# A change to a kernel

A Trainium2 kernel in raw Bass. Each change is traced through the code before it is run; then its result is given, and at the end why.

## The inputs

From the reference program:

~~~python
D_MODEL = 1024
BATCH = 1
SEQ = 256
DEPTH = 1
CHUNK = 64
EPS = 1e-6
MLA_HEADS = D_MODEL // 128
MLA_NOPE = 64
MLA_ROPE = 32
MLA_V = 64
Q_LORA = D_MODEL // 4
KV_LORA = D_MODEL // 8
ROPE_THETA = 10000.0
Q_BLOCK = 128
CA_HEADS = D_MODEL // 128
CA_DIM = 64
CA_LEFT = 8
CA_BAND = (CA_LEFT + 1) * CHUNK
REL_MAX = 256
REL_SIZE = CHUNK + REL_MAX
MIX_WIDTH = MLA_HEADS * MLA_V + CA_HEADS * CA_DIM
IN_WIDTH = Q_LORA + KV_LORA + MLA_ROPE + 3 * CA_HEADS * CA_DIM
N_EXPERTS = 32
TOP_K = 4
D_EXPERT = D_MODEL
SWIGLU_LIMIT = 7.0
SWIGLU_ALPHA = 1.702
ROW_BLOCK = 256
kernel_name = 'hybrid_mla_chunkattn_moe'
_drawn_inputs = setup_inputs
def setup_inputs(seed: int = 0) -> dict:
    key = jax.random.key(seed)
    ks = jax.random.split(key, 24)
    L, D, E, F = DEPTH, D_MODEL, N_EXPERTS, D_EXPERT
    nrm = lambda k, shape, s: jax.random.normal(k, shape, jnp.float32) * s
    gain = lambda k, shape: 1.0 + 0.02 * jax.random.normal(k, shape, jnp.float32)
    return {
        'x': nrm(ks[0], (BATCH, SEQ, D), 1.0),
        'c': nrm(ks[1], (BATCH, D), 1.0),
        'w_ada': nrm(ks[2], (L, D, 6 * D), D ** -0.5),
        'b_ada': nrm(ks[3], (L, 6 * D), 0.02),
        'g_pre_mix': gain(ks[4], (L, D)),
        'g_post_mix': gain(ks[5], (L, D)),
        'g_pre_ffn': gain(ks[6], (L, D)),
        'g_post_ffn': gain(ks[7], (L, D)),
        'w_in': nrm(ks[8], (L, D, IN_WIDTH), D ** -0.5),
        'g_q': gain(ks[9], (L, Q_LORA)),
        'w_qb': nrm(ks[10], (L, Q_LORA, MLA_HEADS * (MLA_NOPE + MLA_ROPE)), Q_LORA ** -0.5),
        'g_kv': gain(ks[11], (L, KV_LORA)),
        'w_kvb': nrm(ks[12], (L, KV_LORA, MLA_HEADS * (MLA_NOPE + MLA_V)), KV_LORA ** -0.5),
        'rel_bias': nrm(ks[13], (L, CA_HEADS, REL_SIZE), 0.5),
        'w_o': nrm(ks[14], (L, MIX_WIDTH, D), MIX_WIDTH ** -0.5),
        'w_router': nrm(ks[15], (L, D, E), D ** -0.5),
        'b_router': nrm(ks[16], (L, E), 0.01),
        'w_gu': nrm(ks[17], (L, E, D, 2 * F), D ** -0.5),
        'b_gu': nrm(ks[18], (L, E, 2 * F), 0.02),
        'w_down': nrm(ks[19], (L, E, F, D), F ** -0.5),
        'b_down': nrm(ks[20], (L, E, D), 0.02),
    }
def setup_inputs(seed=0):
    import zlib
    import numpy as np
    out = dict(_drawn_inputs(seed))
    spreads = {}
    factors = {'g_post_ffn': 6.283, 'g_q': 3.543, 'b_gu': 6.095, 'b_down': 8.0}
    for name, (base, spread) in spreads.items():
        noise = np.random.default_rng([zlib.crc32(name.encode()), seed]).standard_normal(out[name].shape)
        drawn = base * np.exp(spread * noise) if base else spread * noise
        out[name] = __import__('jax').numpy.asarray(drawn.astype(out[name].dtype))
    for name, factor in factors.items():
        out[name] = (out[name] * factor).astype(out[name].dtype)
    return out
~~~

## The kernel

This version passes the check below. Parts that the changes do not touch are left out, as marked.

~~~python
from contextlib import ExitStack
import numpy as np
import concourse.bass as bass
from concourse import mybir
ALU = mybir.AluOpType
ACT = mybir.ActivationFunctionType
AX = mybir.AxisListType
F32 = mybir.dt.float32
BF16 = mybir.dt.bfloat16
I32 = mybir.dt.int32
U32 = mybir.dt.uint32
P = 128
D = 1024
KC = D // P
SEQ = 256
TH = SEQ // P
CHUNK = 64
EPS = 1e-6
HEADS = 8
NOPE, ROPE, VD = 64, 32, 64
QK = NOPE + ROPE
HALF = ROPE // 2
QL, KVL = D // 4, D // 8
ZA = QL + KVL + ROPE
CAW = HEADS * 64
E = 32
F = D
TOPK = 4
LIMIT, ALPHA = 7.0, 1.702
NEG = -1e30
SLOT = 64
MAXBLK = SEQ // SLOT
JOBS = 64
UNIT = 4096
ARENA = 21600
UNITS = 6
RING = 9
TURN = 3
GU_UNITS = 4
SH1, SC1, GT1, SH2, SC2, GT2 = range(6)
GAINED = [SC1, GT1, SC2, GT2]
QW = D // 4
C_ID, C_MASK, C_IOTA, C_TRI, C_ROPE, C_TRIE, C_SEL3, C_J, C_EPS, C_END = np.cumsum(
    [0, P, 2 * P, SEQ, P, 2 * 2 * HALF, E + 1, E, 1, 1]).tolist()
SC_BANK = [0, 1, 6]
GROUPS = []
for mixer in range(2):
# ... lines 48 to 51 left out
def shape_constants():
    c = np.zeros((P, C_END), np.float32)
    p = np.arange(P)
    c[:, C_ID:C_ID + P] = np.eye(P)
    c[:CHUNK, C_MASK + P + CHUNK:C_MASK + 2 * P] = NEG
    c[:, C_IOTA:C_IOTA + SEQ] = np.arange(SEQ)
    c[:, C_TRI:C_TRI + P] = p[:, None] < p[None, :]
    inv = np.float32(10000.0) ** (-np.arange(HALF, dtype=np.float32) / np.float32(HALF))
    ang = np.arange(SEQ, dtype=np.float32)[:, None] * inv[None, :].astype(np.float32)
    for t in range(TH):
# ... lines 62 to 64 left out
    c[:3 * E, C_SEL3:C_SEL3 + E] = np.tile(np.eye(E), (3, 1))
# ... lines 66 to 68 left out
def build(nc, x, c, w_ada, b_ada, g_pre_mix, g_post_mix, g_pre_ffn, g_post_ffn, w_in, g_q, w_qb,
          g_kv, w_kvb, rel_bias, w_o, w_router, b_router, w_gu, b_gu, w_down, b_down, consts, out):
    ctx = ExitStack()
    with ctx:
        def sb(name, shape, dt=F32):
            return ctx.enter_context(nc.sbuf_tensor(name, shape, dt))
        def sem(name):
            return ctx.enter_context(nc.semaphore(name))
# ... lines 77 to 81 left out
        cst = sb("cst", [P, C_END])
# ... lines 83 to 85 left out
        b3 = sb("b3", [3 * E, 2 * F], BF16)
        small = sb("small", [P, 136])
        ident = cst[:, C_ID:C_ID + P]
        iota = cst[:, C_IOTA:C_IOTA + SEQ]
        tri = cst[:, C_TRI:C_TRI + P]
        eps = cst[:, C_EPS:C_EPS + 1]
        at = [0]
        def take(shape, dt=F32, start=None):
            n = int(np.prod(shape[1:]))
            w = n if dt != BF16 else (n + 1) // 2
            s = at[0] if start is None else start
            if start is None:
                at[0] += w
                assert at[0] <= ARENA, at[0]
            v = arena[0:shape[0], s:s + w]
            if dt != F32:
                v = v.bitcast(dt)
            if len(shape) == 3:
                v = v.rearrange("p (a b) -> p a b", a=shape[1])
            if len(shape) == 4:
                v = v.rearrange("p (a b c) -> p a b c", a=shape[1], b=shape[2])
            return v
# ... lines 108 to 139 left out
        bd = mod[0:E, 0:4, :].rearrange("p v n -> p (v n)")
        wr = gain[:, 0, :].rearrange("p (k e) -> p k e", k=KC)
        GT = gain[0:E, 1, :]
        at[0] = (RING - UNITS) * UNIT
        base_hb = at[0]
        hb = take([P, TH, 3, D], BF16)
        bc_gt2 = take([P, D])
        xgT = take([P, KC * SLOT])
        gm = take([P, 512])
        sg = take([P, 512])
        up1 = take([P, 512])
        act_b = take([P, 512])
        actT = take([P, 512])
        y_sb = take([P, 512])
        sel = take([P, TH, SLOT], BF16)
        selG = take([P, TH, 2, SLOT])
        selGT = take([P, SEQ])
        bsel = take([3 * E, SLOT], BF16)
        lg = take([P, TH, E])
        top = take([P, TH, 8])
        topi = take([P, TH, 8], U32)
        topf = take([P, TH, 8])
        gates = take([P, TH, 8])
        M = take([P, TH, E])
        G = take([P, TH, E])
        posm = take([P, TH, E])
        oh = take([P, TH, E])
        brt = take([P, E])
        nbc = take([E, 4])
        jt = take([JOBS, 72])
        tab = take([1, 256], I32)
        out_sb = take([P, TH, D], start=base_hb)
        T_J, T_NB, T_E, T_B = 0, E + 1, 2 * E + 1, 2 * E + 1 + JOBS
        cc, ecc, rcc = small[:, 0:8], small[:, 8:16], small[:, 16:24]
        cols = small[:, 24:40]
# ... lines 175 to 182 left out
        ps = ctx.enter_context(nc.psum_tensor("ps", [P, 8, 512], F32))
        L = {n: sem("in_" + n) for n in (
# ... lines 185 to 188 left out
        S = {n: sem(n) for n in (
# ... lines 190 to 192 left out
            "b3_ok", "sc_ps", "sc_sb", "max_ok", "exp_ok", "pT_ps", "pT_act", "pT_dve", "pv_ps", "o_ok", "oT_ps", "oT_act",
            "oT_dve", "bc_ps", "bc_sb", "wo_ps", "o_rms", "x1_ok", "x1_sq", "x1_rms", "h2_ok", "h2T_ps", "h2T_sb", "hb_ok", "hb_sub", "rows_clear",
            "lg_ps", "g_exp", "gate_ok", "G_ok", "cnt_ps", "nb_ok", "end_ps", "je_ok", "row_ps", "tab_ok", "pos_ok", "GT_ps",
            "GT_sb", "sum_clear", "chain_v", "chain_a", "chain_p",
            "sel_ok", "selG_ok", "gath_ps", "xg_ok", "gate_ps", "up_ok", "comb_ps", "selT_ps", "selT_sb", "gm_ok", "sig_ok", "act_ok",
            "actT_ps", "actT_sb", "y_sb", "f_rms", "res_ok", "stored")}
        arrived = [sem(f"unit_arrived{u}") for u in range(RING)]
        used = [sem(f"unit_used{u}") for u in range(UNITS)]
# ... lines 201 to 207 left out
        def ada_w(u):
            return ring[:, u:u + 2, :].rearrange("p a b -> p (a b)").rearrange("p (j n) -> p j n", j=KC)
# ... lines 210 to 215 left out
        w_om = ring[:, 4:6, :].rearrange("p a b -> p (a b)").rearrange("p (k n) -> p k n", k=KC)
        def place(m, u):
            return (UNITS * m + u) % RING
        def arrival(turn, m, u):
            return 16 * (UNITS * TURN // RING * turn + (UNITS * m + u) // RING + 1)
        def weights(m, u):
            return ring[:, place(m, u), :].rearrange("p (k n) -> p k n", k=2 if u < GU_UNITS else 4)
        def load(sp, e, m, u):
            if u < GU_UNITS:
                src = gu_v[bass.ds(e, 1), :, 2 * u:2 * u + 2, :]
            else:
                src = dn_v[bass.ds(e, 1), :, 4 * (u - GU_UNITS):4 * (u - GU_UNITS) + 4, :]
            sp.dma_start(weights(m, u), src.rearrange("a p k n -> p (a k) n")).then_inc(arrived[place(m, u)], 16)
        block = ctx.enter_context(nc.Block())
        @block.sync
        def _(sp):
            def ada(v):
                for half in (slice(0, KC // 2), slice(KC // 2, KC)):
                    sp.dma_start(ada_w(ada_at[v])[:, half, :],
                                 ada_v[:, half, v * D:(v + 1) * D]).then_inc(L[ada_in[v]][half.start // 4], 16)
# ... lines 236 to 288 left out
            def follow(e, m):
                jobs_done = sp.value_load(tab[0:1, bass.ds(T_J + 1 + e, 1)], min_val=1, max_val=JOBS)
                for u in range(UNITS):
                    ahead, nu = divmod(u + RING, UNITS)
                    if isinstance(e, int) and e + ahead >= E:
                        break
                    sp.wait_ge(used[u], jobs_done)
                    load(sp, e + ahead, (m + ahead) % TURN, nu)
# ... lines 297 to 305 left out
        def _(pool):
            chain = [0]
            def link(ins):
                chain[0] += 1
                ins.then_inc(S["chain_p"], 1)
                pool.wait_ge(S["chain_p"], chain[0])
            link(nc.gpsimd.memset(mod[:, :, :], 0.0))
            link(nc.gpsimd.memset(gain[:, :, :], 0.0))
            nc.gpsimd.memset(small[:, 131:132], 0.0).then_inc(S["rows_clear"], 1)
            pool.wait_ge(S["rows_clear"], 1)
            link(nc.gpsimd.memset(bias[0:CHUNK, :, 0:CHUNK], NEG))
            nc.gpsimd.memset(ones, 1.0).then_inc(S["ones_ok"], 1)
            pool.wait_ge(S["ones_ok"], 1)
            pool.wait_ge(L["bgu"], 48)
            r = b_gu_f
            link(nc.gpsimd.tensor_copy(b3[:, :], r))
            for first in (E, 2 * E):
                for i in range(first // E, 3):
                    rows = slice(i * E, (i + 1) * E)
                    link(nc.gpsimd.tensor_tensor(r[rows, :], r[rows, :], b3[rows, :], ALU.subtract))
                    link(nc.gpsimd.tensor_copy(b3[rows, :], r[rows, :]))
            nc.gpsimd.memset(small[:, 129:130], 0.0).then_inc(S["b3_ok"], 1)
            pool.wait_ge(S["mod_ok"], 6)
            pool.dma_start(wr, w_router[0].rearrange("(k p) n -> p k n", p=P)).then_inc(L["wr"], 16)
            pool.dma_start(brt, b_router.partition_broadcast(P)[:, 0, :]).then_inc(L["wr"], 16)
            pool.wait_ge(S["bc_ps"], 4)
            pool.dma_start(bd, b_down[0]).then_inc(L["bd"], 16)
            for t in range(TH):
                for i in range(2):
                    pool.wait_ge(S["hb_ok"], 3 * t + i + 1)
                    if i == 0:
                        pool.wait_ge(S["h2T_ps"], t + 1)
                    nc.gpsimd.tensor_tensor(h2[:, t, :], h2[:, t, :], hb[:, t, i, :],
                                            ALU.subtract).then_inc(S["hb_sub"], 1)
        @block.tensor
        def _(pe):
            mm = nc.tensor.matmul
            def transposes(blocks, dst):
                for i, (src, m) in enumerate(blocks):
                    last = nc.tensor.transpose(dst[0:m, i * P:(i + 1) * P], src, ident)
                return last
            def ada(v, bank, col, rows=range(KC)):
                w = ada_w(ada_at[v])
                for j in rows:
                    if j % 4 == 0 or j == rows[0]:
                        pe.wait_ge(L[ada_in[v]][j // 4], 16)
                    for g in range(4):
                        last = mm(ps[32 * g:32 * g + 32, bank, col:col + QW], silu_c[:, j, :],
                                  w[:, j, g * QW:(g + 1) * QW], start=(j == 0), stop=(j == KC - 1))
                if rows[-1] == KC - 1:
                    last.then_inc(S["ada_ps"], 1)
            def spread(v, bank):
                for g in range(4):
                    last = mm(ps[:, bank + g // 2, (g % 2) * QW:(g % 2 + 1) * QW],
                              ident[:, 32 * g:32 * g + 1].to_broadcast([P, P]), mod[:, v, :],
                              start=True, stop=True)
                last.then_inc(S["bc_ps"], 1)
# ... lines 363 to 440 left out
            def scores(i):
                mixer, b, heads = GROUPS[i]
                K = (b + 1) * P
# ... lines 444 to 456 left out
            def transposed(i):
                pe.wait_ge(S["exp_ok"], i + 1)
                if i >= 2:
                    pe.wait_ge(S["pT_act" if i % 2 == 0 else "pT_dve"], i // 2)
                transposes([(p_sb[:, i % 3, j * P:(j + 1) * P], P) for j in range(4)],
                           ps[:, 2 + i % 2, :]).then_inc(S["pT_ps"], 1)
# ... lines 463 to 524 left out
            mm(ps[:, 1, 2 * E:3 * E], ones.to_broadcast([P, P]), M[:, 0, :], start=False,
               stop=True).then_inc(S["cnt_ps"], 1)
            for t in range(TH):
                last = nc.tensor.transpose(ps[0:E, 2, t * P:(t + 1) * P], G[:, t, :], ident)
            last.then_inc(S["GT_ps"], 1)
            pe.wait_ge(S["nb_ok"], 1)
            nb = nbc[:, 0:1]
            trie = cst[0:E, C_TRIE:C_TRIE + E + 1]
            mm(ps[0:JOBS, 3, 0:E], nb.to_broadcast([E, JOBS]), trie[:, 1:E + 1], start=True, stop=True)
            mm(ps[0:JOBS, 3, E:2 * E], nb.to_broadcast([E, JOBS]), ident[0:E, 0:E], start=True,
               stop=True).then_inc(S["end_ps"], 1)
            pe.wait_ge(S["je_ok"], 1)
            mm(ps[0:1, 4, T_J:T_J + E + 1], nb, trie, start=True, stop=True)
            mm(ps[0:1, 4, T_NB:T_NB + E], nb, ident[0:E, 0:E], start=True, stop=True)
            mm(ps[0:1, 4, T_E:T_E + JOBS], jt[:, 64:65], ident[0:JOBS, 0:JOBS], start=True, stop=True)
            mm(ps[0:1, 4, T_B:T_B + JOBS], jt[:, 65:66], ident[0:JOBS, 0:JOBS], start=True,
               stop=True).then_inc(S["row_ps"], 1)
            GATE, UP, Y, TR = 4, 5, 6, 7
            def gather():
                for k in range(KC):
                    n = 0
                    for t in range(TH):
                        for i in range(3):
                            last = mm(ps[:, GATE, k * SLOT:(k + 1) * SLOT], hb[:, t, i, k * P:(k + 1) * P],
                                      sel[:, t, :], start=(n == 0), stop=(n == 5))
                            n += 1
                last.then_inc(S["gath_ps"], 1)
            def combine(done=None):
                for t in range(TH):
                    for n in range(2):
                        last = mm(ps[:, 2 * t + n, :], selGT[64 * n:64 * n + 64, t * P:(t + 1) * P],
                                  y_sb[64 * n:64 * n + 64, :], start=False, stop=True, skip_group_check=True)
                    if done is not None:
                        last.then_inc(done, 1)
            pe.wait_ge(S["hb_ok"], 3 * TH)
            pe.wait_ge(S["b3_ok"], 1)
            pe.wait_ge(S["tab_ok"], 1)
            pe.wait_ge(S["sel_ok"], 1)
            gather()
            def bias_down():
                pe.wait_ge(S["GT_sb"], 1)
                pe.wait_ge(L["bd"], 16)
                for t in range(TH):
                    for n in range(2):
                        mm(ps[:, 2 * t + n, :], GT[:, t * P:(t + 1) * P], bd[:, n * 512:(n + 1) * 512],
                           start=False, stop=True, skip_group_check=True)
            def expert(turn, m):
                e = turn * TURN + m
                blocks = pe.value_load(tab[0:1, bass.ds(T_NB + e, 1)], min_val=1, max_val=MAXBLK)
                before = pe.value_load(tab[0:1, bass.ds(T_J + e, 1)], min_val=0, max_val=JOBS)
                with pe.Fori(0, blocks) as blk:
                    job = pe.snap(before + blk)
                    pe.wait_ge(S["xg_ok"], job + 1)
                    for bank in range(2):
                        for g in range(2):
                            mm(ps[64 * g:64 * g + 64, GATE + bank, :], bsel,
                               b3[:, bank * F + 512 * g:bank * F + 512 * g + 512], start=True, stop=False)
                    for u in range(GU_UNITS):
                        pe.wait_ge(arrived[place(m, u)], arrival(turn, m, u))
                        last_unit = u == GU_UNITS - 1
                        seq = ([(bank, k) for bank in range(2) for k in range(2)] if last_unit else
                               [(bank, k) for k in range(2) for bank in range(2)])
                        for bank, k in seq:
                            kk = 2 * u + k
                            for g in range(2):
                                last = mm(ps[64 * g:64 * g + 64, GATE + bank, :], xgT[:, kk * SLOT:(kk + 1) * SLOT],
                                          weights(m, u)[:, k, bank * F + 512 * g:bank * F + 512 * g + 512],
                                          start=False, stop=(kk == KC - 1))
                            if last_unit and (bank, k) == (0, 1):
                                last.then_inc(S["gate_ps"], 1)
                        last.then_inc(used[u], 1)
                    pe.wait_ge(S["y_sb"], job + 1)
                    pe.wait_ge(S["sum_clear"], 1)
                    pe.wait_ge(S["selT_sb"], job + 1)
                    combine()
                    pe.wait_ge(S["selG_ok"], job + 1)
                    for t in range(TH):
                        last = nc.tensor.transpose(ps[:, Y, t * P:(t + 1) * P],
                                                   selG[:, t, :, :].rearrange("p a s -> p (a s)"), ident)
                    last.then_inc(S["selT_ps"], 1)
                    pe.wait_ge(S["act_ok"], job + 1)
                    transposes([(act_b[:, j * P:(j + 1) * P], P) for j in range(4)],
                               ps[:, TR, :]).then_inc(S["actT_ps"], 1)
                    pe.wait_ge(S["sel_ok"], job + 2)
                    gather()
                    pe.wait_ge(S["actT_sb"], job + 1)
                    pe.wait_ge(S["selT_sb"], job + 2)
                    for d in range(2):
                        pe.wait_ge(arrived[place(m, GU_UNITS + d)], arrival(turn, m, GU_UNITS + d))
                        for j in range(4):
                            for n in range(2):
                                last = mm(ps[64 * n:64 * n + 64, Y, :], actT[:, j * P + 64 * d:j * P + 64 * d + 64],
                                          weights(m, GU_UNITS + d)[:, j, 512 * n:512 * n + 512],
                                          start=(d == 0 and j == 0), stop=(d == 1 and j == 3))
                        last.then_inc(used[GU_UNITS + d], 1)
            with pe.Fori(0, E // TURN) as turn:
                for m in range(TURN):
                    expert(turn, m)
            for m in range(E % TURN):
                expert(E // TURN, m)
                if m == 0:
                    bias_down()
            total = pe.value_load(tab[0:1, T_J + E:T_J + E + 1], min_val=E, max_val=JOBS)
            pe.wait_ge(S["y_sb"], total + 1)
            combine(S["comb_ps"])
        @block.scalar
        def _(act):
            a = nc.scalar.activation
            chain = [0]
            def link(ins):
                chain[0] += 1
                ins.then_inc(S["chain_a"], 1)
                act.wait_ge(S["chain_a"], chain[0])
            act.dma_start(gq_col, g_q[0].rearrange("(k p) -> p k", p=P)).then_inc(L["gcol"], 16)
            act.dma_start(gkv_col, g_kv[0].rearrange("(k p) -> p k", p=P)).then_inc(L["gcol"], 16)
# ... lines 640 to 642 left out
            for t in range(TH):
                link(a(xn[:, t, :], xs[:, t, :], ACT.Square, accum_out=ssq[:, t:t + 1]))
            act.wait_ge(L["cst"], 16)
            a(rms[:, 0:2], ssq[:, 0:2], ACT.Sqrt, bias=eps, scale=1.0 / D).then_inc(S["x_rms"], 1)
            act.wait_ge(S["col_ok"], 1)
# ... lines 648 to 691 left out
            def exps(i):
                mixer, b, heads = GROUPS[i]
                K = (b + 1) * P
                act.wait_ge(S["max_ok"], i + 1)
                if i >= 3:
                    act.wait_ge(S["pT_ps"], i - 2)
                for n, h in enumerate(heads):
                    r = (2 * mixer + b) * HEADS + h
                    last = a(p_sb[:, i % 3, n * K:(n + 1) * K], s_sb[:, i % 3, n * K:(n + 1) * K], ACT.Exp,
                             bias=nmax[:, 4 * (i % 3) + n:4 * (i % 3) + n + 1], accum_out=rsum[:, r:r + 1])
                last.then_inc(S["exp_ok"], 1)
# ... lines 703 to 715 left out
            def row(i):
                act.wait_ge(S["bc_ps"], i + 1)
                b, dst = 2 * (i % 2), bc[i] if i < 3 else bc_gt2
                nc.scalar.copy(dst.rearrange("p (n c) -> p n c", n=2), ps[:, b:b + 2, :]).then_inc(S["bc_sb"], 1)
# ... lines 720 to 771 left out
        def _(dve):
            v = nc.vector
            chain = [0]
            def link(ins):
                chain[0] += 1
                ins.then_inc(S["chain_v"], 1)
                dve.wait_ge(S["chain_v"], chain[0])
# ... lines 779 to 788 left out
            def mod_row(i, vec, bank, col):
                dve.wait_ge(S["ada_ps"], i + 1)
                if i == 0:
                    dve.wait_ge(L["bada"], 16)
                    dve.wait_ge(L["gain"], 64)
                first = v.tensor_tensor(mod[:, vec, :], ps[:, bank, col:col + QW], mod[:, vec, :], ALU.add)
                if vec in GAINED:
                    link(first)
                    plus = 1.0 if vec in (SC1, SC2) else 0.0
                    first = v.scalar_tensor_tensor(mod[:, vec, :], mod[:, vec, :], plus,
                                                   gain[:, GAINED.index(vec), :], ALU.add, ALU.mult)
                first.then_inc(S["mod_ok"], 1)
# ... lines 801 to 820 left out
            def rotate(x1, x2, shape, t, tmp):
                cs = cst[:, C_ROPE + 2 * HALF * t:C_ROPE + 2 * HALF * t + HALF]
                sn = cst[:, C_ROPE + 2 * HALF * t + HALF:C_ROPE + 2 * HALF * (t + 1)]
                if len(shape) == 3:
                    cs, sn = cs.unsqueeze(1).to_broadcast(shape), sn.unsqueeze(1).to_broadcast(shape)
                v.tensor_tensor(tmp[0], x1, cs, ALU.mult)
                v.tensor_tensor(tmp[1], x2, sn, ALU.mult)
                v.tensor_tensor(tmp[2], x2, cs, ALU.mult)
                link(v.tensor_tensor(tmp[3], x1, sn, ALU.mult))
                v.tensor_tensor(x1, tmp[0], tmp[1], ALU.subtract)
                return v.tensor_tensor(x2, tmp[2], tmp[3], ALU.add)
# ... lines 832 to 905 left out
            for t in range(TH):
# ... lines 907 to 916 left out
                link(v.scalar_tensor_tensor(h2[:, t, :], xs[:, t, :], rstd[:, 2 + t:3 + t], bc[2],
                                            ALU.mult, ALU.mult))
                v.tensor_tensor(h2[:, t, :], h2[:, t, :], bc[1], ALU.add).then_inc(S["h2_ok"], 1)
            dve.wait_ge(S["lg_ps"], 1)
            dve.wait_ge(L["wr"], 32)
# ... lines 922 to 925 left out
            link(last)
            v.tensor_scalar(nb_neg, top[:, :, 0], -1.0, None, ALU.mult).then_inc(S["gate_ok"], 1)
            for t in range(TH):
                last = v.max_index(topi[:, t, :], top[:, t, :], lg[:, t, :])
# ... lines 930 to 947 left out
                        link(last)
            last.then_inc(S["G_ok"], 1)
            dve.wait_ge(S["cnt_ps"], 1)
            cnt = ps[0:E, 1, 0:1]
            for i in range(1, MAXBLK):
                last = v.tensor_scalar(nbc[:, i:i + 1], cnt, float(SLOT * i), None, ALU.is_gt)
            link(last)
            link(v.tensor_tensor(nbc[:, 1:2], nbc[:, 1:2], nbc[:, 2:3], ALU.add))
            v.scalar_tensor_tensor(nbc[:, 0:1], nbc[:, 1:2], 1.0, nbc[:, 3:4], ALU.add, ALU.add).then_inc(S["nb_ok"], 1)
            link(v.scalar_tensor_tensor(posm, ps[:, 1, E:3 * E].rearrange("p (t e) -> p t e", t=TH), 1.0, M,
                                        ALU.add, ALU.mult))
            v.tensor_scalar(posm, posm, -1.0, None, ALU.add).then_inc(S["pos_ok"], 1)
            dve.wait_ge(S["GT_ps"], 1)
            v.tensor_copy(GT, ps[0:E, 2, 0:SEQ]).then_inc(S["GT_sb"], 1)
            dve.wait_ge(S["end_ps"], 1)
            link(v.tensor_scalar(jt[:, 0:E], ps[0:JOBS, 3, 0:E], cst[0:JOBS, C_J:C_J + 1], None, ALU.is_le))
            link(v.tensor_tensor(jt[:, E:2 * E], jt[:, 0:E], ps[0:JOBS, 3, E:2 * E], ALU.mult))
            link(v.tensor_reduce(jt[:, 64:66], jt[:, 0:2 * E].rearrange("p (a e) -> p a e", a=2), AX.X, ALU.add))
            v.tensor_scalar(jt[:, 64:65], jt[:, 64:65], float(E - 1), None, ALU.min)
            link(v.tensor_tensor(jt[:, 65:66], cst[0:JOBS, C_J:C_J + 1], jt[:, 65:66], ALU.subtract))
            v.tensor_scalar(jt[:, 65:66], jt[:, 65:66], float(MAXBLK - 1), float(SLOT), ALU.min,
                            ALU.mult).then_inc(S["je_ok"], 1)
            dve.wait_ge(S["row_ps"], 1)
            v.tensor_copy(tab[:, 0:T_B + JOBS], ps[0:1, 4, 0:T_B + JOBS]).then_inc(S["tab_ok"], 1)
            dve.wait_ge(S["tab_ok"], 1)
            dve.wait_ge(S["pos_ok"], 1)
            def expert_and_slots(job):
                ex = dve.value_load(tab[0:1, bass.ds(T_E + job, 1)], min_val=0, max_val=E - 1)
                first = dve.value_load(tab[0:1, bass.ds(T_B + job, 1)], min_val=0, max_val=SEQ - SLOT)
                return ex, cst[:, bass.ds(C_IOTA + first, SLOT)]
            def select_tokens(ex, slots):
                v.tensor_copy(bsel, cst[0:3 * E, bass.ds(C_SEL3 + ex, 1)].to_broadcast([3 * E, SLOT]))
                for t in range(TH):
                    last = v.tensor_scalar(sel[:, t, :], slots, posm[:, t, bass.ds(ex, 1)], None, ALU.is_equal)
                last.then_inc(S["sel_ok"], 1)
            def select_gates(ex, slots):
                for t in range(TH):
                    last = v.tensor_scalar(selG[:, t, :, :], slots.unsqueeze(1).to_broadcast([P, 2, SLOT]),
                                           posm[:, t, bass.ds(ex, 1)], G[:, t, bass.ds(ex, 1)], ALU.is_equal, ALU.mult)
                last.then_inc(S["selG_ok"], 1)
            ex, slots = expert_and_slots(0)
            select_tokens(ex, slots)
            select_gates(ex, slots)
            v.memset(y_sb, 0.0).then_inc(S["y_sb"], 1)
            v.memset(selGT, 0.0).then_inc(S["selT_sb"], 1)
            v.memset(ps[:, 0:4, :], 0.0).then_inc(S["sum_clear"], 1)
            total = dve.value_load(tab[0:1, T_J + E:T_J + E + 1], min_val=E, max_val=JOBS)
            with dve.Fori(0, total) as job:
                ex, slots = expert_and_slots(job + 1)
                dve.wait_ge(S["gate_ps"], job + 1)
                v.tensor_scalar(gm, ps[:, 4, :], LIMIT, None, ALU.min).then_inc(S["gm_ok"], 1)
                select_tokens(ex, slots)
                dve.wait_ge(S["sig_ok"], job + 1)
                v.tensor_tensor(gm, gm, sg, ALU.mult)
                dve.wait_ge(used[GU_UNITS - 1], job + 1)
                v.tensor_scalar(up1, ps[:, 5, :], LIMIT, -LIMIT, ALU.min, ALU.max).then_inc(S["up_ok"], 1)
                dve.wait_ge(S["up_ok"], job + 1)
                v.scalar_tensor_tensor(act_b, up1, 1.0, gm, ALU.add, ALU.mult).then_inc(S["act_ok"], 1)
                dve.wait_ge(S["actT_ps"], job + 1)
                v.tensor_copy(actT, ps[:, 7, :]).then_inc(S["actT_sb"], 1)
                select_gates(ex, slots)
            for t in range(TH):
                dve.wait_ge(S["f_rms"], t + 1)
                link(v.reciprocal(rstd[:, t:t + 1], rms[:, t:t + 1]))
                link(v.scalar_tensor_tensor(out_sb[:, t, :].rearrange("p (n c) -> p n c", n=2),
                                            ps[:, 2 * t:2 * t + 2, :], rstd[:, t:t + 1],
                                            bc_gt2.rearrange("p (n c) -> p n c", n=2), ALU.mult, ALU.mult))
                v.tensor_tensor(out_sb[:, t, :], out_sb[:, t, :], xs[:, t, :], ALU.add).then_inc(S["res_ok"], 1)
_INS = ['x', 'c', 'w_ada', 'b_ada', 'g_pre_mix', 'g_post_mix', 'g_pre_ffn', 'g_post_ffn', 'w_in', 'g_q', 'w_qb',
        'g_kv', 'w_kvb', 'rel_bias', 'w_o', 'w_router', 'b_router', 'w_gu', 'b_gu', 'w_down', 'b_down']
_OUTS = [((1, SEQ, D), 'float32')]
def kernel(**inputs):
# ... lines 1020 to 1025 left out
    for name in _INS + ['consts']:
        a = shape_constants() if name == 'consts' else _np.ascontiguousarray(inputs[name])
        arrays[f"in_{name}_dram"] = a
        args.append(nc.dram_tensor(f"in_{name}_dram", a.shape, _mybir.dt.from_np(a.dtype), kind="ExternalInput").ap())
    for i, (shape, dtype) in enumerate(_OUTS):
        dt = _mybir.dt.from_np(_np.dtype(dtype))
        args.append(nc.dram_tensor(f"out_{i}_dram", shape, dt, kind="ExternalOutput").ap())
# ... lines 1033 to 1037 left out
~~~

## The check

Each version is built for the chip and then run in the instruction-level simulator with its race detector on. The run must end, and the outputs must be finite and agree with the reference within bounds. A version can fail by a data race, a semaphore race, a deadlock, NaN or inf, wrong values, a read of memory that it has not written, or a refusal by the build. The simulator fills memory that was never written with NaN and refuses most reads of bytes that still belong to an earlier tile. The race detector takes semaphore waits and drains, with what follows from them, as order. Queue order serves between TensorE's matmuls and transposes, except in the row-tile case below; on another engine it does not order a compute instruction's write after an earlier compute instruction's read, whatever the distance. It also counts as data races, when nothing orders them, two engines on one PSUM bank and 32-partition quadrant, reads included; two matmuls from different row tiles of one tiling mode into one bank and quadrant; and two Pool instructions in which different Q7 cores both read or both write the same 16 partitions, the cores being counted from each operand's start partition. A wait on an engine's compute instruction covers its earlier compute instructions. Most reads of SBUF or PSUM bytes last written under another tensor's name are refused, padding included.

## Change 1, to the kernel above

~~~diff
--- before.py
+++ after.py
@@ -29,10 +29,11 @@
 LIMIT, ALPHA = 7.0, 1.702
 NEG = -1e30
 SLOT = 64
+FEW = SLOT // 2
 MAXBLK = SEQ // SLOT
 JOBS = 64
 UNIT = 4096
-ARENA = 21600
+ARENA = 21300
 UNITS = 6
 RING = 9
 TURN = 3
@@ -40,8 +41,8 @@
 SH1, SC1, GT1, SH2, SC2, GT2 = range(6)
 GAINED = [SC1, GT1, SC2, GT2]
 QW = D // 4
-C_ID, C_MASK, C_IOTA, C_TRI, C_ROPE, C_TRIE, C_SEL3, C_J, C_EPS, C_END = np.cumsum(
-    [0, P, 2 * P, SEQ, P, 2 * 2 * HALF, E + 1, E, 1, 1]).tolist()
+C_ID, C_MASK, C_IOTA, C_FEW, C_TRI, C_ROPE, C_TRIE, C_SEL3, C_J, C_EPS, C_END = np.cumsum(
+    [0, P, 2 * P, SEQ, SEQ, P, 2 * 2 * HALF, E + 1, E, 1, 1]).tolist()
 SC_BANK = [0, 1, 6]
 GROUPS = []
 for mixer in range(2):
@@ -55,6 +56,7 @@
     c[:, C_ID:C_ID + P] = np.eye(P)
     c[:CHUNK, C_MASK + P + CHUNK:C_MASK + 2 * P] = NEG
     c[:, C_IOTA:C_IOTA + SEQ] = np.arange(SEQ)
+    c[:, C_FEW:C_FEW + SEQ] = np.arange(SEQ) // SLOT * SLOT + np.arange(SEQ) % FEW
     c[:, C_TRI:C_TRI + P] = p[:, None] < p[None, :]
     inv = np.float32(10000.0) ** (-np.arange(HALF, dtype=np.float32) / np.float32(HALF))
     ang = np.arange(SEQ, dtype=np.float32)[:, None] * inv[None, :].astype(np.float32)
@@ -147,6 +149,7 @@
         xgT = take([P, KC * SLOT])
         gm = take([P, 512])
         sg = take([P, 512])
+        base_up = at[0]
         up1 = take([P, 512])
         act_b = take([P, 512])
         actT = take([P, 512])
@@ -155,20 +158,22 @@
         selG = take([P, TH, 2, SLOT])
         selGT = take([P, SEQ])
         bsel = take([3 * E, SLOT], BF16)
+        M = take([P, TH, E])
+        G = take([P, TH, E])
+        posm = take([P, TH, E])
+        brt = take([P, E])
+        tab = take([1, 256], I32)
+        out_sb = take([P, TH, D], start=base_hb)
+        at[0] = base_up
         lg = take([P, TH, E])
         top = take([P, TH, 8])
         topi = take([P, TH, 8], U32)
         topf = take([P, TH, 8])
         gates = take([P, TH, 8])
-        M = take([P, TH, E])
-        G = take([P, TH, E])
-        posm = take([P, TH, E])
         oh = take([P, TH, E])
-        brt = take([P, E])
-        nbc = take([E, 4])
-        jt = take([JOBS, 72])
-        tab = take([1, 256], I32)
-        out_sb = take([P, TH, D], start=base_hb)
+        nbc = take([E, 14])
+        jt = take([JOBS, 3 * E + 6])
+        assert at[0] <= base_up + 512
         T_J, T_NB, T_E, T_B = 0, E + 1, 2 * E + 1, 2 * E + 1 + JOBS
         cc, ecc, rcc = small[:, 0:8], small[:, 8:16], small[:, 16:24]
         cols = small[:, 24:40]
@@ -528,16 +533,18 @@
                 last = nc.tensor.transpose(ps[0:E, 2, t * P:(t + 1) * P], G[:, t, :], ident)
             last.then_inc(S["GT_ps"], 1)
             pe.wait_ge(S["nb_ok"], 1)
-            nb = nbc[:, 0:1]
+            nb, few_neg = nbc[:, 8:9], nbc[:, 10:11]
             trie = cst[0:E, C_TRIE:C_TRIE + E + 1]
             mm(ps[0:JOBS, 3, 0:E], nb.to_broadcast([E, JOBS]), trie[:, 1:E + 1], start=True, stop=True)
-            mm(ps[0:JOBS, 3, E:2 * E], nb.to_broadcast([E, JOBS]), ident[0:E, 0:E], start=True,
+            mm(ps[0:JOBS, 3, E:2 * E], nb.to_broadcast([E, JOBS]), ident[0:E, 0:E], start=True, stop=True)
+            mm(ps[0:JOBS, 3, 2 * E:3 * E], nb.to_broadcast([E, JOBS]), trie[:, 1:E + 1], start=True, stop=False)
+            mm(ps[0:JOBS, 3, 2 * E:3 * E], few_neg.to_broadcast([E, JOBS]), ident[0:E, 0:E], start=False,
                stop=True).then_inc(S["end_ps"], 1)
             pe.wait_ge(S["je_ok"], 1)
             mm(ps[0:1, 4, T_J:T_J + E + 1], nb, trie, start=True, stop=True)
             mm(ps[0:1, 4, T_NB:T_NB + E], nb, ident[0:E, 0:E], start=True, stop=True)
-            mm(ps[0:1, 4, T_E:T_E + JOBS], jt[:, 64:65], ident[0:JOBS, 0:JOBS], start=True, stop=True)
-            mm(ps[0:1, 4, T_B:T_B + JOBS], jt[:, 65:66], ident[0:JOBS, 0:JOBS], start=True,
+            mm(ps[0:1, 4, T_E:T_E + JOBS], jt[:, 3 * E:3 * E + 1], ident[0:JOBS, 0:JOBS], start=True, stop=True)
+            mm(ps[0:1, 4, T_B:T_B + JOBS], jt[:, 3 * E + 4:3 * E + 5], ident[0:JOBS, 0:JOBS], start=True,
                stop=True).then_inc(S["row_ps"], 1)
             GATE, UP, Y, TR = 4, 5, 6, 7
             def gather():
@@ -549,13 +556,23 @@
                                       sel[:, t, :], start=(n == 0), stop=(n == 5))
                             n += 1
                 last.then_inc(S["gath_ps"], 1)
-            def combine(done=None):
+            def combine(parts, done=None):
+                slots, width = P // parts, D // parts
                 for t in range(TH):
-                    for n in range(2):
-                        last = mm(ps[:, 2 * t + n, :], selGT[64 * n:64 * n + 64, t * P:(t + 1) * P],
-                                  y_sb[64 * n:64 * n + 64, :], start=False, stop=True, skip_group_check=True)
+                    for n in range(parts):
+                        on = slice(slots * n, slots * n + slots)
+                        last = mm(ps[:, 2 * t + width * n // 512, width * n % 512:width * n % 512 + width],
+                                  selGT[on, t * P:(t + 1) * P], y_sb[on, 0:width], start=False, stop=True,
+                                  skip_group_check=True)
                     if done is not None:
                         last.then_inc(done, 1)
+            def slots_column(job):
+                return pe.value_load(tab[0:1, bass.ds(T_B + job, 1)], min_val=0, max_val=2 * SEQ - SLOT)
+            def combine_before(job, done=None):
+                with pe.If(slots_column(job - 1) >= SEQ):
+                    combine(4, done)
+                with pe.Else():
+                    combine(2, done)
             pe.wait_ge(S["hb_ok"], 3 * TH)
             pe.wait_ge(S["b3_ok"], 1)
             pe.wait_ge(S["tab_ok"], 1)
@@ -568,55 +585,64 @@
                     for n in range(2):
                         mm(ps[:, 2 * t + n, :], GT[:, t * P:(t + 1) * P], bd[:, n * 512:(n + 1) * 512],
                            start=False, stop=True, skip_group_check=True)
+            def work(turn, m, job, parts):
+                slots, width = P // parts, F // parts
+                pe.wait_ge(S["xg_ok"], job + 1)
+                for bank in range(2):
+                    for g in range(parts):
+                        mm(ps[slots * g:slots * g + slots, GATE + bank, 0:width], bsel[:, 0:slots],
+                           b3[:, bank * F + width * g:bank * F + width * g + width], start=True, stop=False)
+                for u in range(GU_UNITS):
+                    pe.wait_ge(arrived[place(m, u)], arrival(turn, m, u))
+                    last_unit = u == GU_UNITS - 1
+                    seq = ([(bank, k) for bank in range(2) for k in range(2)] if last_unit else
+                           [(bank, k) for k in range(2) for bank in range(2)])
+                    for bank, k in seq:
+                        kk = 2 * u + k
+                        for g in range(parts):
+                            last = mm(ps[slots * g:slots * g + slots, GATE + bank, 0:width],
+                                      xgT[:, kk * SLOT:kk * SLOT + slots],
+                                      weights(m, u)[:, k, bank * F + width * g:bank * F + width * g + width],
+                                      start=False, stop=(kk == KC - 1))
+                        if last_unit and (bank, k) == (0, 1):
+                            last.then_inc(S["gate_ps"], 1)
+                    last.then_inc(used[u], 1)
+                pe.wait_ge(S["y_sb"], job + 1)
+                pe.wait_ge(S["sum_clear"], 1)
+                pe.wait_ge(S["selT_sb"], job + 1)
+                combine_before(job)
+                pe.wait_ge(S["selG_ok"], job + 1)
+                for t in range(TH):
+                    last = nc.tensor.transpose(ps[:, Y, t * P:(t + 1) * P],
+                                               selG[:, t, :, :].rearrange("p a s -> p (a s)"), ident)
+                last.then_inc(S["selT_ps"], 1)
+                pe.wait_ge(S["act_ok"], job + 1)
+                transposes([(act_b[:, j * P:(j + 1) * P], P) for j in range(width // P)],
+                           ps[:, TR, :]).then_inc(S["actT_ps"], 1)
+                pe.wait_ge(S["sel_ok"], job + 2)
+                gather()
+                pe.wait_ge(S["actT_sb"], job + 1)
+                pe.wait_ge(S["selT_sb"], job + 2)
+                for d in range(2):
+                    pe.wait_ge(arrived[place(m, GU_UNITS + d)], arrival(turn, m, GU_UNITS + d))
+                    for k in range(4):
+                        g, j = divmod(4 * d + k, width // P)
+                        for n in range(parts):
+                            last = mm(ps[slots * n:slots * n + slots, Y, 0:width],
+                                      actT[:, j * P + slots * g:j * P + slots * g + slots],
+                                      weights(m, GU_UNITS + d)[:, k, width * n:width * n + width],
+                                      start=(d == 0 and k == 0), stop=(d == 1 and k == 3))
+                    last.then_inc(used[GU_UNITS + d], 1)
             def expert(turn, m):
                 e = turn * TURN + m
                 blocks = pe.value_load(tab[0:1, bass.ds(T_NB + e, 1)], min_val=1, max_val=MAXBLK)
                 before = pe.value_load(tab[0:1, bass.ds(T_J + e, 1)], min_val=0, max_val=JOBS)
                 with pe.Fori(0, blocks) as blk:
                     job = pe.snap(before + blk)
-                    pe.wait_ge(S["xg_ok"], job + 1)
-                    for bank in range(2):
-                        for g in range(2):
-                            mm(ps[64 * g:64 * g + 64, GATE + bank, :], bsel,
-                               b3[:, bank * F + 512 * g:bank * F + 512 * g + 512], start=True, stop=False)
-                    for u in range(GU_UNITS):
-                        pe.wait_ge(arrived[place(m, u)], arrival(turn, m, u))
-                        last_unit = u == GU_UNITS - 1
-                        seq = ([(bank, k) for bank in range(2) for k in range(2)] if last_unit else
-                               [(bank, k) for k in range(2) for bank in range(2)])
-                        for bank, k in seq:
-                            kk = 2 * u + k
-                            for g in range(2):
-                                last = mm(ps[64 * g:64 * g + 64, GATE + bank, :], xgT[:, kk * SLOT:(kk + 1) * SLOT],
-                                          weights(m, u)[:, k, bank * F + 512 * g:bank * F + 512 * g + 512],
-                                          start=False, stop=(kk == KC - 1))
-                            if last_unit and (bank, k) == (0, 1):
-                                last.then_inc(S["gate_ps"], 1)
-                        last.then_inc(used[u], 1)
-                    pe.wait_ge(S["y_sb"], job + 1)
-                    pe.wait_ge(S["sum_clear"], 1)
-                    pe.wait_ge(S["selT_sb"], job + 1)
-                    combine()
-                    pe.wait_ge(S["selG_ok"], job + 1)
-                    for t in range(TH):
-                        last = nc.tensor.transpose(ps[:, Y, t * P:(t + 1) * P],
-                                                   selG[:, t, :, :].rearrange("p a s -> p (a s)"), ident)
-                    last.then_inc(S["selT_ps"], 1)
-                    pe.wait_ge(S["act_ok"], job + 1)
-                    transposes([(act_b[:, j * P:(j + 1) * P], P) for j in range(4)],
-                               ps[:, TR, :]).then_inc(S["actT_ps"], 1)
-                    pe.wait_ge(S["sel_ok"], job + 2)
-                    gather()
-                    pe.wait_ge(S["actT_sb"], job + 1)
-                    pe.wait_ge(S["selT_sb"], job + 2)
-                    for d in range(2):
-                        pe.wait_ge(arrived[place(m, GU_UNITS + d)], arrival(turn, m, GU_UNITS + d))
-                        for j in range(4):
-                            for n in range(2):
-                                last = mm(ps[64 * n:64 * n + 64, Y, :], actT[:, j * P + 64 * d:j * P + 64 * d + 64],
-                                          weights(m, GU_UNITS + d)[:, j, 512 * n:512 * n + 512],
-                                          start=(d == 0 and j == 0), stop=(d == 1 and j == 3))
-                        last.then_inc(used[GU_UNITS + d], 1)
+                    with pe.If(slots_column(job) >= SEQ):
+                        work(turn, m, job, 4)
+                    with pe.Else():
+                        work(turn, m, job, 2)
             with pe.Fori(0, E // TURN) as turn:
                 for m in range(TURN):
                     expert(turn, m)
@@ -626,7 +652,7 @@
                     bias_down()
             total = pe.value_load(tab[0:1, T_J + E:T_J + E + 1], min_val=E, max_val=JOBS)
             pe.wait_ge(S["y_sb"], total + 1)
-            combine(S["comb_ps"])
+            combine_before(total, S["comb_ps"])
         @block.scalar
         def _(act):
             a = nc.scalar.activation
@@ -948,32 +974,36 @@
                         link(last)
             last.then_inc(S["G_ok"], 1)
             dve.wait_ge(S["cnt_ps"], 1)
-            cnt = ps[0:E, 1, 0:1]
-            for i in range(1, MAXBLK):
-                last = v.tensor_scalar(nbc[:, i:i + 1], cnt, float(SLOT * i), None, ALU.is_gt)
-            link(last)
-            link(v.tensor_tensor(nbc[:, 1:2], nbc[:, 1:2], nbc[:, 2:3], ALU.add))
-            v.scalar_tensor_tensor(nbc[:, 0:1], nbc[:, 1:2], 1.0, nbc[:, 3:4], ALU.add, ALU.add).then_inc(S["nb_ok"], 1)
+            link(v.tensor_copy(nbc[:, 12:13], ps[0:E, 1, 0:1]))
+            link(v.tensor_scalar(nbc[:, 0:8], iota[0:E, 0:SEQ:FEW], nbc[:, 12:13], None, ALU.is_lt))
+            link(v.tensor_reduce(nbc[:, 8:10], nbc[:, 0:8].rearrange("p (b a) -> p a b", a=2), AX.X, ALU.add))
+            link(v.tensor_scalar(nbc[:, 8:9], nbc[:, 8:9], 1.0, None, ALU.max))
+            v.tensor_tensor(nbc[:, 10:11], nbc[:, 9:10], nbc[:, 8:9], ALU.subtract).then_inc(S["nb_ok"], 1)
             link(v.scalar_tensor_tensor(posm, ps[:, 1, E:3 * E].rearrange("p (t e) -> p t e", t=TH), 1.0, M,
                                         ALU.add, ALU.mult))
             v.tensor_scalar(posm, posm, -1.0, None, ALU.add).then_inc(S["pos_ok"], 1)
             dve.wait_ge(S["GT_ps"], 1)
             v.tensor_copy(GT, ps[0:E, 2, 0:SEQ]).then_inc(S["GT_sb"], 1)
             dve.wait_ge(S["end_ps"], 1)
-            link(v.tensor_scalar(jt[:, 0:E], ps[0:JOBS, 3, 0:E], cst[0:JOBS, C_J:C_J + 1], None, ALU.is_le))
+            j_col = cst[0:JOBS, C_J:C_J + 1]
+            j_ex, j_blk, j_few, j_out = (jt[:, 3 * E + i:3 * E + i + 1] for i in (0, 1, 2, 4))
+            v.tensor_scalar(jt[:, 2 * E:3 * E], ps[0:JOBS, 3, 2 * E:3 * E], j_col, None, ALU.is_le)
+            link(v.tensor_scalar(jt[:, 0:E], ps[0:JOBS, 3, 0:E], j_col, None, ALU.is_le))
             link(v.tensor_tensor(jt[:, E:2 * E], jt[:, 0:E], ps[0:JOBS, 3, E:2 * E], ALU.mult))
-            link(v.tensor_reduce(jt[:, 64:66], jt[:, 0:2 * E].rearrange("p (a e) -> p a e", a=2), AX.X, ALU.add))
-            v.tensor_scalar(jt[:, 64:65], jt[:, 64:65], float(E - 1), None, ALU.min)
-            link(v.tensor_tensor(jt[:, 65:66], cst[0:JOBS, C_J:C_J + 1], jt[:, 65:66], ALU.subtract))
-            v.tensor_scalar(jt[:, 65:66], jt[:, 65:66], float(MAXBLK - 1), float(SLOT), ALU.min,
-                            ALU.mult).then_inc(S["je_ok"], 1)
+            link(v.tensor_reduce(jt[:, 3 * E:3 * E + 3], jt[:, 0:3 * E].rearrange("p (a e) -> p a e", a=3), AX.X,
+                                 ALU.add))
+            v.tensor_tensor(j_few, j_few, j_ex, ALU.subtract)
+            link(v.tensor_tensor(j_blk, j_col, j_blk, ALU.subtract))
+            v.tensor_scalar(j_ex, j_ex, float(E - 1), None, ALU.min)
+            link(v.tensor_scalar(j_blk, j_blk, float(MAXBLK - 1), float(SLOT), ALU.min, ALU.mult))
+            v.scalar_tensor_tensor(j_out, j_few, float(SEQ), j_blk, ALU.mult, ALU.add).then_inc(S["je_ok"], 1)
             dve.wait_ge(S["row_ps"], 1)
             v.tensor_copy(tab[:, 0:T_B + JOBS], ps[0:1, 4, 0:T_B + JOBS]).then_inc(S["tab_ok"], 1)
             dve.wait_ge(S["tab_ok"], 1)
             dve.wait_ge(S["pos_ok"], 1)
             def expert_and_slots(job):
                 ex = dve.value_load(tab[0:1, bass.ds(T_E + job, 1)], min_val=0, max_val=E - 1)
-                first = dve.value_load(tab[0:1, bass.ds(T_B + job, 1)], min_val=0, max_val=SEQ - SLOT)
+                first = dve.value_load(tab[0:1, bass.ds(T_B + job, 1)], min_val=0, max_val=2 * SEQ - SLOT)
                 return ex, cst[:, bass.ds(C_IOTA + first, SLOT)]
             def select_tokens(ex, slots):
                 v.tensor_copy(bsel, cst[0:3 * E, bass.ds(C_SEL3 + ex, 1)].to_broadcast([3 * E, SLOT]))
~~~

### Trace

1. The hunks, in order.
- Constants: `FEW` = 32, `ARENA` 21600 to 21300, a new 256-column block `C_FEW` in `cst` right after `C_IOTA`.
- `shape_constants`: fills `C_FEW` with the block start plus the position modulo 32.
- Arena: `lg`, `top`, `topi`, `topf`, `gates`, `oh`, `nbc` ([E,14]) and `jt` ([64,102]) move onto the words of `up1`; `M`, `G`, `posm`, `brt`, `tab` move down.
- TensorE tables: `nb` is `nbc[:, 8:9]`, `few_neg` is `nbc[:, 10:11]`, two more matmuls into bank 3, new `jt` columns 96 and 100.
- `combine(parts)`, `slots_column`, `combine_before`: row slices of 128/parts partitions into banks 0 to 3, chosen by `tab`.
- `work(turn, m, job, parts)` replaces the job body; banks 4, 5, 6, 7; same semaphores.
- Final call becomes `combine_before(total, S["comb_ps"])`.
- VectorE: new block counts in `nbc`, new job table in `jt`, wider bound on `first`.

2. Does the arena fit? Start 3 × 4096 = 12288 words. `hb` 3072, `bc_gt2` 1024, seven buffers of 512 = 3584, giving 19968. `sel` 64, `selG` 256, `selGT` 256, `bsel` 32 give 20576. `M`, `G`, `posm` 192, `brt` 32, `tab` 256 give 21056, which is 84224 bytes against 85200. The overlay takes 64 + 32 + 32 + 64 + 14 + 102 = 308 words, under 512. `cst` grows 1024 bytes while `ARENA` shrinks 1200 bytes. The takes of lines 108 to 139 are left out.

3. Is the overlay on `up1` ordered? `up1` is first written in the VectorE job loop. `link` waits on `chain_v` cover VectorE's earlier reads of `lg`, `top`, `oh`. TensorE's last reads of `nbc` and `jt` end with `row_ps`, and `dve.wait_ge(S["row_ps"], 1)` precedes the loop. All are views of the one tensor `mem`, so no foreign name is read. ScalarE's use of `gates` is in left-out lines.

4. Block counts. `iota[0:E, 0:SEQ:FEW]` is 0, 32, ..., 224; `nbc[:, 0:8]` is 1 where that value is below the count. The view `p (b a) -> p a b` sums even columns (0, 64, 128, 192) into column 8 and odd columns (32, 96, 160, 224) into column 9.
- count 0: 0 raised to 1 by `max`, odd sum 0, `few_neg` = -1.
- count 20: nb 1, `few_neg` -1.
- count 40: nb 1, `few_neg` 0.
- count 70: nb 2, odd sum 1, `few_neg` -1.
Each instruction is linked and the last carries `nb_ok`. `few_neg` is -1 exactly when the last block holds at most 32 tokens.

5. Bank 3 accumulation. The three `start=True` matmuls write columns 0:32, 32:64, 64:96 in order; the fourth has `start=False` on 64:96. The Trainium skill, "PSUM — Partial Sum Buffer", says a first matmul clears the bits of the bank but not the data, so the earlier columns keep their values and the third matmul sets the bits the fourth adds onto. All four read partitions 0:32, one row tile. Columns 64:96 hold end[e] + few_neg[e].

6. Job table. `j_few` = count of e with end[e] + few_neg[e] ≤ j, minus `j_ex`. With end = 1, 2 and both experts few: j = 0 gives 1 − 0 = 1; j = 1 gives 2 − 1 = 1. For j ≥ total both counts are 32, so 0. `j_out` = 256 × few + 64 × block, at most 448 = 2·SEQ − SLOT, and `C_IOTA + 256` is `C_FEW`. Does `v.tensor_scalar(j_ex, j_ex, ..., ALU.min)` overwrite `j_ex` before `j_few` has read it? The link on the `j_blk` subtraction stands between them and covers the earlier instruction. Column 99 is never read. Total jobs are at most 32 + 1024/64 = 48, so `T_E + job + 1` stays inside the table.

7. `slots_column(job - 1)` at job 0 reads index `T_B - 1` = 128, the expert entry of job 63. That entry is written by the `tab` copy and equals 31, inside 0 to 448 and below 256, so `combine(2)` runs on the zeroed `selGT` and `y_sb`. Whether the builder takes the expression `T_B + job - 1` is not visible in the printed lines.

8. Is any expert few? 256 tokens × 4 choices / 32 experts is a mean of 32, so some expert has at most 32 tokens unless loads split otherwise; an expert with more than 32 forces another below 32, and all equal to 32 makes all few. `work(..., 4)` and the following `combine(4)` run on every schedule.

9. `work` with parts 4: slots 32, width 256. Gate and up write partitions 32g:32g+32, columns 0:256 of banks 4 and 5: different quadrants, each opened by its own `start=True`, contraction over full rows. Columns 256:512 are not written. The first few job may be job 0: bank 4 was filled by `gather` (8 × 64 columns), while earlier writers of banks 5, 6 and 7 above column 256 lie in left-out lines. VectorE still reads `ps[:, 5, :]` and `ps[:, 7, :]` whole; those columns feed nothing, since only 2 blocks of `act_b` are transposed and the down projection reads only blocks j = 0 and 1 of `actT`. Down projection: `divmod(4*d + k, 2)` gives (0,0), (0,1), (1,0) ... (3,1), feature offset 256g + 128j = 128 × (4d + k), matching weight row block 4d + k. The `C_FEW` slots repeat 0..31 twice, and the broadcast by 2 gives four copies over 128 partitions, matching four parts of `y_sb`. Increments per job equal the old body in both branches.

10. `combine` with parts 2, t = 0: n = 0 reads partitions 0:64 into bank 0, n = 1 reads 64:128 into bank 1. Different row tiles go to different banks; bank 0 and bank 2 both come from rows 0:64.

11. `combine` with parts 4, t = 0:
- n = 0: rows 0:32, `ps[:, 0, 0:256]`.
- n = 1: rows 32:64, 256 // 512 = 0, `ps[:, 0, 256:512]`.
- n = 2: rows 64:96, `ps[:, 1, 0:256]`.
- n = 3: rows 96:128, `ps[:, 1, 256:512]`.
Do n = 0 and n = 1 meet in one bank and quadrant? Both write all 128 output partitions of bank 0, from row tiles 0 and 32 of the 32-row mode. They are issued back to back with no semaphore wait or drain between them; `done` is attached only after the n loop. The Trainium skill, "PSUM — Partial Sum Buffer", says different row tiles cannot access one bank at the same time and that software must synchronise them. The check gives queue order no force across row tiles, and disjoint columns do not separate them. `skip_group_check=True` by its name concerns the accumulation group and adds no wait. This is an unordered PSUM bank conflict, repeated in banks 1, 2 and 3.

12. Weighing. Space, tables, indices and semaphore counts close. A read of unwritten upper columns in banks 5 to 7 or a builder refusal of `job - 1` is only possible and rests on unseen lines. The conflict of step 11 is certain once a few job is combined, in the next job or the final `combine_before`, and step 8 shows such a job exists. The forecast is a data race in bank 0 between the n = 0 and n = 1 matmuls of `combine(4)`.

Verdict before the run: it fails with a data race (chance of passing: 6 in 100).

### Result

The version failed with a data race.

~~~text
PsumBankConflict: PSUM bank conflict (core 0): PE WRITE(ps) and the earlier PE WRITE(ps) both use PSUM bank 0, partitions 0-31, and nothing orders them: the earlier instruction is PE instruction #890 and engine PE is only synchronized with PE instructions through #817. PSUM collision: two Tensor Engine matmuls from different row tiles (stationary operands at SBUF partitions 0 and 32, tiling mode 32x128) write the same PSUM bank quadrant (partitions 0-127 and 0-127) without ordering. The PE array runs different row tiles of one tiling mode concurrently; on trn2 this is NRT error 1004 (PSUM_COLLISION) at 4 or more fp32 columns per matmul and silently wrong sums at 1-2 columns.
Prior Instruction I-1714 :  PE Matmult out=[dt.float32@ps_set:[[4096, 128], [1, 256]]] in=[dt.float32@mem_set+44032:[[45876, 32], [1, 256]], dt.float32@mem_set+44864:[[45876, 32], [1, 128]]] start_tensor_calc=False stop_tensor_calc=True tile_size=(32, 128) tile_position=(0, 0) 
Current Instruction I-1715 :  PE Matmult out=[dt.float32@ps_set+256:[[4096, 128], [1, 256]]] in=[dt.float32@mem_set+1512064:[[45876, 32], [1, 256]], dt.float32@mem_set+1512896:[[45876, 32], [1, 128]]] start_tensor_calc=False stop_tensor_calc=True tile_size=(32, 128) tile_position=(32, 0) 
~~~

## Trying a fix

Step 11 found it: I-1714 and I-1715 are n = 0 and n = 1 of `combine(4)`, row tiles 0 and 32, bank 0. Here a wait or an explicit drain can separate the row tiles sharing a bank. `bias_down`, row tile 0 on banks 0 to 3, needs one too before the next `combine(4)`.

~~~diff
--- before.py
+++ after.py
@@ -199,5 +199,5 @@
             "oT_dve", "bc_ps", "bc_sb", "wo_ps", "o_rms", "x1_ok", "x1_sq", "x1_rms", "h2_ok", "h2T_ps", "h2T_sb", "hb_ok", "hb_sub", "rows_clear",
             "lg_ps", "g_exp", "gate_ok", "G_ok", "cnt_ps", "nb_ok", "end_ps", "je_ok", "row_ps", "tab_ok", "pos_ok", "GT_ps",
-            "GT_sb", "sum_clear", "chain_v", "chain_a", "chain_p",
+            "GT_sb", "sum_clear", "chain_v", "chain_a", "chain_p", "comb_turn", "bd_done",
             "sel_ok", "selG_ok", "gath_ps", "xg_ok", "gate_ps", "up_ok", "comb_ps", "selT_ps", "selT_sb", "gm_ok", "sig_ok", "act_ok",
             "actT_ps", "actT_sb", "y_sb", "f_rms", "res_ok", "stored")}
@@ -557,21 +557,27 @@
                             n += 1
                 last.then_inc(S["gath_ps"], 1)
-            def combine(parts, done=None):
+            def combine(parts, job, done=None):
                 slots, width = P // parts, D // parts
-                for t in range(TH):
-                    for n in range(parts):
-                        on = slice(slots * n, slots * n + slots)
-                        last = mm(ps[:, 2 * t + width * n // 512, width * n % 512:width * n % 512 + width],
-                                  selGT[on, t * P:(t + 1) * P], y_sb[on, 0:width], start=False, stop=True,
-                                  skip_group_check=True)
-                    if done is not None:
-                        last.then_inc(done, 1)
+                turns = parts // 2
+                for first in range(turns):
+                    if first > 0:
+                        pe.wait_ge(S["comb_turn"], job + 1)
+                    for t in range(TH):
+                        for n in range(first, parts, turns):
+                            on = slice(slots * n, slots * n + slots)
+                            last = mm(ps[:, 2 * t + width * n // 512, width * n % 512:width * n % 512 + width],
+                                      selGT[on, t * P:(t + 1) * P], y_sb[on, 0:width], start=False, stop=True,
+                                      skip_group_check=True)
+                        if done is not None and first == turns - 1:
+                            last.then_inc(done, 1)
+                        elif first == 0 and t == TH - 1:
+                            last.then_inc(S["comb_turn"], 1)
             def slots_column(job):
                 return pe.value_load(tab[0:1, bass.ds(T_B + job, 1)], min_val=0, max_val=2 * SEQ - SLOT)
             def combine_before(job, done=None):
                 with pe.If(slots_column(job - 1) >= SEQ):
-                    combine(4, done)
+                    combine(4, job, done)
                 with pe.Else():
-                    combine(2, done)
+                    combine(2, job, done)
             pe.wait_ge(S["hb_ok"], 3 * TH)
             pe.wait_ge(S["b3_ok"], 1)
@@ -584,6 +590,8 @@
                 for t in range(TH):
                     for n in range(2):
-                        mm(ps[:, 2 * t + n, :], GT[:, t * P:(t + 1) * P], bd[:, n * 512:(n + 1) * 512],
-                           start=False, stop=True, skip_group_check=True)
+                        last = mm(ps[:, 2 * t + n, :], GT[:, t * P:(t + 1) * P], bd[:, n * 512:(n + 1) * 512],
+                                  start=False, stop=True, skip_group_check=True)
+                last.then_inc(S["bd_done"], 1)
+                pe.wait_ge(S["bd_done"], 1)
             def work(turn, m, job, parts):
                 slots, width = P // parts, F // parts
~~~

Each turn of `combine(4)` now gives a bank one row tile: 0 and 64, then, after the wait, 32 and 96. Both branches raise `comb_turn` once per job, so `job + 1` is exact; the final call needs it only with four parts. The `actT_sb` wait orders successive jobs, and `bd_done` covers `bias_down`. The remaining risks are unseen reads of unwritten columns, wrong values or a shortage of semaphores; a pass is likelier than not. Chance of passing: 77 in 100.

The patched version passed the check.

The pass confirms that the wait on `comb_turn` cures the conflict and that its counts close; the patched version was not run on a chip. TensorE gives up running on between the two turns. No run tested `bd_done` alone: no printed line orders `bias_down` before the next `combine(4)`, but the waits behind the later rises of `y_sb` and `selT_sb` are left out, so its need is likely rather than proven.

## Why change 1 failed

The rule stands in the Trainium skill, "PSUM — Partial Sum Buffer": two TensorE writes from different row tiles of one tiling mode must not meet unordered in one bank and quadrant. It gives an error at 4 or more fp32 columns; these write 256, so a chip would be harmed too. Before the change, `ps[:, 2 * t + n, :]` gave each 64-row tile its own banks.

The trace in hindsight. Steps 8 and 11 decided it and hold: the four-part path runs, and its neighbouring row tiles share a bank. Step 11 looked only inside `combine`; it did not set `bias_down`, which also writes from a 32-row tile into banks 0 to 3, against the next `combine(4)`.

The builder accepted `slots_column(job - 1)`, which step 7 left open: the kernel was built and run, and the patched version keeps that line. The possible unwritten read above column 256 in banks 5 to 7 (step 9) met no refusal in the patched version, whose edits do not touch those reads. Steps 2, 3 and 9 rested partly on left-out lines: the earlier takes, ScalarE's use of `gates`, and the earlier writers of those banks.

To carry over. When a change narrows the partition slices that feed matmuls into more row tiles, list the PSUM bank of each slice, and of any other matmul in the same tiling mode that writes those banks. Writes from two row tiles of one tiling mode that share a bank and quadrant need order between them, from a semaphore wait or a drain, even when their columns are disjoint.
